# A change to a kernel

A Trainium2 kernel in raw Bass for eight cores. Each change is traced through the code before it is run; then its result is given, and at the end why.

## The inputs

From the reference program:

~~~python
D_MODEL = 1024
BATCH = 1
SEQ = 512
DEPTH = 2
GRID_W = 64
HA = 8
DA = 64
QB = 128
T5_BUCKETS = 32
T5_MAX_DIST = 128
HB = 16
DB = D_MODEL // HB
NA_ROWS = 8
NA_COLS = 16
D_FF = 2816
PLE_DIM = 256
EPS = 1e-6
kernel_name = "hybrid_diffattn_natten_macaron_encoder"
_drawn_inputs = setup_inputs
def setup_inputs(seed: int = 0) -> dict:
    key = jax.random.key(seed)
    ks = jax.random.split(key, 24)
    n_a = (DEPTH + 1) // 2
    n_b = DEPTH // 2
    f32 = jnp.float32
    nrm = lambda k, shape, s: (jax.random.normal(k, shape, f32) * s)
    return {
        "x": nrm(ks[0], (BATCH, SEQ, D_MODEL), 1.0),
        "p": nrm(ks[1], (DEPTH, BATCH, SEQ, PLE_DIM), 1.0),
        "norm_gains": 1.0 + nrm(ks[2], (DEPTH, 4, D_MODEL), 0.02),
        "w_ffn_in": nrm(ks[3], (DEPTH, 2, D_MODEL, 2 * D_FF), D_MODEL ** -0.5),
        "w_ffn_out": nrm(ks[4], (DEPTH, 2, D_FF, D_MODEL), D_FF ** -0.5),
        "t5_table": nrm(ks[5], (T5_BUCKETS, HA), 0.1),
        "a_w_qkv": nrm(ks[6], (n_a, D_MODEL, 3 * D_MODEL), D_MODEL ** -0.5),
        "a_w_o": nrm(ks[7], (n_a, HA * 2 * DA, D_MODEL), D_MODEL ** -0.5),
        "a_q_gain": 1.0 + nrm(ks[8], (n_a, DA), 0.02),
        "a_k_gain": 1.0 + nrm(ks[9], (n_a, DA), 0.02),
        "a_lambda": nrm(ks[10], (n_a, 4, DA), 0.1),
        "a_subln_gain": 1.0 + nrm(ks[11], (n_a, 2 * DA), 0.02),
        "b_w_qkv": nrm(ks[12], (n_b, D_MODEL, 3 * D_MODEL), D_MODEL ** -0.5),
        "b_w_o": nrm(ks[13], (n_b, HB * DB, D_MODEL), D_MODEL ** -0.5),
        "b_q_gain": 1.0 + nrm(ks[14], (n_b, DB), 0.02),
        "b_k_gain": 1.0 + nrm(ks[15], (n_b, DB), 0.02),
        "b_rpb": nrm(ks[16], (n_b, HB, 2 * NA_ROWS - 1, 2 * NA_COLS - 1), 0.1),
        "w_ple_gate": nrm(ks[17], (DEPTH, D_MODEL, D_MODEL), D_MODEL ** -0.5),
        "b_ple_gate": nrm(ks[18], (DEPTH, D_MODEL), 0.01),
        "w_ple_proj": nrm(ks[19], (DEPTH, PLE_DIM, D_MODEL), PLE_DIM ** -0.5),
    }
def setup_inputs(seed=0):
    import zlib
    import numpy as np
    out = dict(_drawn_inputs(seed))
    spreads = {}
    factors = {'a_q_gain': 5.059,
     'a_k_gain': 4.429,
     'a_subln_gain': 4.496,
     'b_q_gain': 8.0,
     'b_k_gain': 8.0,
     'b_rpb': 20.034,
     'b_ple_gate': 38.0}
    for name, (base, spread) in spreads.items():
        noise = np.random.default_rng([zlib.crc32(name.encode()), seed]).standard_normal(out[name].shape)
        drawn = base * np.exp(spread * noise) if base else spread * noise
        out[name] = __import__('jax').numpy.asarray(drawn.astype(out[name].dtype))
    for name, factor in factors.items():
        out[name] = (out[name] * factor).astype(out[name].dtype)
    return out
~~~

## The kernel

This version passes the check below. Parts that the changes do not touch are left out, as marked.

~~~python
import math
from contextlib import ExitStack
import numpy as np
import concourse.bass as bass
from concourse import mybir
F32 = mybir.dt.float32
F32R = mybir.dt.float32r
ALU = mybir.AluOpType
ACT = mybir.ActivationFunctionType
CORES = 8
P = 128
D = 1024
S = 512
# ... lines 14 to 16 left out
GRID_W = 64
ROWS = S // GRID_W
# ... lines 19 to 24 left out
DT = D // P
FT = FF // P
PT = PLE // P
MASKED = -1e30
LAMBDA_INIT = 0.8 - 0.6 * math.exp(0.0)
OWN_C = GRID_W // CORES
LEFT_C = NA_COLS // 2
WIN_C = LEFT_C + OWN_C + NA_COLS // 2 - 1
W = ROWS * WIN_C
O = ROWS * OWN_C
# ... lines 35 to 40 stand in the diff
KQ = S + W
FULL, WIN, OWN = "full", "win", "own"
MODE_IN = [FULL, WIN, WIN]
WIDTH = {FULL: S, WIN: W}
MODE_NORM = [FULL, FULL, WIN, WIN, WIN, WIN]
SLOT = DT * P
RING, RING_WIN, SPARE = 4, 8, 7
LO_AHEAD, LO_AHEAD_GATE = 5, 4
IN2_FIRST = 6
# ... lines 50 to 53 left out
STEP = 256
# ... lines 55 to 57 left out
def _stage(key, sizes, raw):
    FIRST[key] = len(CHUNKS)
    for n in sizes:
        CHUNKS.append((n, raw))
for _l in range(2):
    for _j in range(2):
# ... lines 64 to 68 left out
        else:
            _stage(("out", _f), [b - a for a, b in zip(OUT_CUTS, OUT_CUTS[1:])] * DT, _raw)
# ... lines 71 to 76 left out
N_CHUNKS = len(CHUNKS)
# ... lines 78 to 88 left out
HI_COUNT = {}
for _n in range(N_SPLIT):
    if not CHUNKS[_n][1]:
        HI_COUNT[_n] = len(HI_COUNT) + 1
# ... lines 93 to 108 left out
PLACE, RAW_BEFORE, HI_BEFORE, TURN = [], [], [], []
_last, _turns = {}, {}
for _n in range(N_CHUNKS):
# ... lines 112 to 115 left out
    PLACE.append(_at)
# ... lines 117 to 142 left out
def trunk(nc, ins, out):
    base = (nc.sbuf_base + 31) // 32 * 32
    with ExitStack() as ctx:
        def sem(name):
            return ctx.enter_context(nc.semaphore(name))
        cursor = [base]
        def place(name, shape, dt, at=None):
            cur = cursor if at is None else at
            t = nc.alloc_sbuf_tensor_at(name, shape, dt, offset=cur[0])
            cur[0] += -(-int(np.prod(shape[1:])) * 4 // 32) * 32
            return t
        w_buf = []
        w_raw = []
        def triple(i, cur):
            at = [(cursor if cur is None else cur)[0] + SLOT * 4]
            w_raw.append([place(f"w_raw{i}_{part}", (P, SLOT), F32, at) for part in (1, 2)])
            w_buf.append([place(f"w_raw{i}", (P, SLOT), F32, cur),
                          place(f"w_hi{i}", (P, SLOT), F32R, cur),
                          place(f"w_lo{i}", (P, SLOT), F32R, cur)])
        for i in range(RING):
# ... lines 163 to 169 stand in the diff
        lam = place("lam", (P, 8), F32)
        pace = place("pace", (P, 1), F32)
        row_max = place("row_max", (P, 2, 2), F32)
        neg_max = place("neg_max", (P, 2, 2), F32)
        row_sum = place("row_sum", (P, 2, 2), F32)
        inv_sum = place("inv_sum", (P, 2, 2), F32)
        inv_tok = place("inv_tok", (P, 4), F32)
        own_sums = place("own_sums", (P, 2), F32)
        own_root = place("own_root", (P, 2), F32)
        own_y2 = place("own_y2", (P, 2), F32)
        own_inv = place("own_inv", (P, 2), F32)
        inv_rms = place("inv_rms", (P, S), F32)
# ... lines 182 to 187 stand in the diff
        x_lo = place("x_lo", (P, DT, S), F32R)
        for i in range(RING, RING_WIN):
            triple(i, extra)
        assert extra[0] == cursor[0]
        shared = cursor[0]
        c = [shared]
        act_hi = place("act_hi", (P, FT, S), F32R, c)
        act_lo = place("act_lo", (P, FT, S), F32R, c)
        tail = c[0]
        g_full = [place(f"g_full{i}", (P, S), F32, c) for i in range(2)]
        u_full = [place(f"u_full{i}", (P, S), F32, c) for i in range(2)]
# ... lines 199 to 201 left out
        lam_in = place("lam_in", (P, 4 * DH), F32, [shared + (2 * FT - 1) * S * 4])
        c = [shared]
        v_a = place("v_a", (P, 4, D), F32, c)
        o_a = place("o_a", (P, DT, W), F32, c)
        c = [shared + max(c[0] - shared, FT * W2 * 4 + (DT * W + DT * W2) * 4)]
# ... lines 207 to 209 left out
        k_hi = place("k_hi", (P, S), F32R, c)
        k_lo = place("k_lo", (P, S), F32R, c)
        q_hi = place("q_hi", (P, W), F32R, c)
        q_lo = place("q_lo", (P, W), F32R, c)
        s_a = [place(f"s_a{i}", (P, 2, S), F32, c) for i in range(2)]
# ... lines 215 to 218 left out
        c = [shared + (4 * D + DT * W2) * 4]
        bias_a = [place(f"bias_a{i}", (P, S), F32, c) for i in range(2)]
        assert c[0] <= shared + (FT * W2 + DT * W + DT * W2) * 4
        c = [shared]
        act_w = place("act_w", (P, FT, W2), F32R, c)
        c_own = [shared]
# ... lines 225 to 227 left out
        w_spare = [place(f"w_spare{i}", (P, SLOT), F32, c_own) for i in range(SPARE - 2)]
# ... lines 229 to 236 left out
        w_spare += [place(f"w_spare{i}", (P, SLOT), F32, own_at) for i in range(SPARE - 2, SPARE)]
# ... lines 238 to 255 left out
        q_sum = place("q_sum", (P, DT), F32, c)
        q_y2 = place("q_y2", (P, DT), F32, c)
        s_b = [place(f"s_b{i}", (P, FAST), F32, c) for i in range(2)]
        at_b = [place(f"at_b{i}", (P, 2, P), F32, c) for i in range(2)]
        o_b = place("o_b", (P, DT, P), F32, c)
        h_t = place("h_t", (P, HALF), F32, c)
        x_o = place("x_o", (P, DT, O), F32, c)
        p_o = place("p_o", (P, PT, O), F32, c)
        ends.append(c[0])
        assert max(ends) <= nc.sbuf_usable_end, (max(ends), nc.sbuf_usable_end)
# ... lines 266 to 273 stand in the diff
        w_in = {(i, part): sem(f"w_in{i}_{part}") for i in range(RING_WIN) for part in range(3)}
        w_in.update({("spare", i): sem(f"w_in_spare{i}") for i in range(SPARE)})
        own_consts_in = sem("own_consts_in")
        eps_set = sem("eps_set")
        warm_set = sem("warm_set")
        gains_scaled = sem("gains_scaled")
        lam_step = sem("lam_step")
        lam_exp = sem("lam_exp")
        v_half_done = sem("v_half_done")
        pads_set = sem("pads_set")
        hi_ready = sem("hi_ready")
        lo_pool = sem("lo_pool")
        lo_dve = sem("lo_dve")
# ... lines 287 to 337 left out
        for l in range(2):
# ... lines 339 to 345 left out
            X.append({n: sem(f"{n}_{'AB'[l]}") for n in names})
        def window(t):
            return t.rearrange("p (r c) -> p r c", c=GRID_W)[:, :, 0:WIN_C]
        def rows(t, cols):
            return t.rearrange("p (r c) -> p r c", c=cols)
# ... lines 351 to 354 left out
        def split_wait(eng, n):
            eng.wait_ge(lo_dve if n in BY_DVE else lo_pool, LO_COUNT[n])
        def raw_of(n):
            i, part = PLACE[n]
            if i == "spare":
                return w_spare[part][:]
            return w_buf[i][0][:] if part == 0 else w_raw[i][part - 1][:]
        class Ahead:
            hi = 0
            lo = 0
        def split_hi(act, upto):
            while Ahead.hi <= min(upto, N_SPLIT - 1):
                n = Ahead.hi
                Ahead.hi += 1
                if CHUNKS[n][1]:
                    continue
                i, size = PLACE[n][0], CHUNKS[n][0] * P
                act.wait_ge(w_in[PLACE[n]], 16 * TURN[n])
                if HI_BEFORE[n] is not None:
                    act.wait_ge(chunk_done, HI_BEFORE[n] + 1)
                act.copy(w_buf[i][1][:, 0:size], w_buf[i][0][:, 0:size]).then_inc(hi_ready, 1)
        def low(eng, n, done):
            i, size = PLACE[n][0], CHUNKS[n][0] * P
            eng.wait_ge(hi_ready, HI_COUNT[n])
# ... lines 379 to 384 stand in the diff
                Ahead.lo += 1
                if n in BY_DVE and not CHUNKS[n][1]:
                    low(dve, n, lo_dve)
        def ahead_of(n):
            if n < N_WIN - RING:
                return n + RING
            if N_WIN <= n < N_WIN + 3:
                return n + LO_AHEAD
            return n + RING_WIN - 1
        def weights_wait(pe, n):
            if CHUNKS[n][1]:
                pe.wait_ge(w_in[PLACE[n]], 16 * TURN[n])
            else:
                split_wait(pe, n)
        def block(pe, mode, bank, n, b, x, first, last):
            i = PLACE[n][0]
            cols = slice(b * P, (b + 1) * P)
            hi, lo = w_buf[i][1][:, cols], w_buf[i][2][:, cols]
            if mode == WIN:
                pe.matmul(ps[:, bank, 0:W2], hi, x[:, 0:W2], start=first, stop=False)
                return pe.matmul(ps[:, bank, 0:W], lo, x[:, 0:W], start=False, stop=last)
            block_high(pe, bank, n, b, x, first)
            return block_low(pe, bank, n, b, x, last)
        def block_high(pe, bank, n, b, x, first):
            hi = w_buf[PLACE[n][0]][1][:, b * P:(b + 1) * P]
            pe.matmul(ps[:, bank, :], hi, x[0], start=first, stop=False)
            pe.matmul(ps[:, bank, :], hi, x[1], start=False, stop=False)
        def block_low(pe, bank, n, b, x, last):
            lo = w_buf[PLACE[n][0]][2][:, b * P:(b + 1) * P]
            return pe.matmul(ps[:, bank, :], lo, x[0], start=False, stop=last)
        def side_copy(act, key, src):
# ... lines 416 to 422 left out
            act.copy(dst, src).then_inc(side_ready, 1)
# ... lines 424 to 445 left out
        def norm_act_high(act, nu, m):
            gain = gains[:, nu * DT + m:nu * DT + m + 1]
# ... lines 448 to 473 left out
        def norm_dve_low(dve, nu, m):
            n = nu * DT + m
            gain, src = gains[:, n:n + 1], h_of(nu)[:, m, :]
            hi, lo = x_parts(nu, m)
            dve.wait_ge(xh_ready, n + 1)
            dve.scalar_tensor_tensor(out=lo, in0=src, scalar=gain, in1=hi.bitcast(F32),
                                     op0=ALU.mult, op1=ALU.subtract).then_inc(xl_ready, 1)
            if nu == 1:
                dve.wait_ge(xwh_ready, m + 1)
                dve.scalar_tensor_tensor(out=rows(xw_a[:, m, W:W2], WIN_C), in0=window(src),
                                         scalar=gain,
                                         in1=rows(xw_a[:, m, 0:W].bitcast(F32), WIN_C),
                                         op0=ALU.mult, op1=ALU.subtract).then_inc(xwl_ready, 1)
# ... lines 487 to 509 left out
            dve.tensor_tensor(inv_rms[:, 0:n], a, b, ALU.mult).then_inc(inv_ready, 1)
            dve.wait_ge(inv_ready, 3 * nu + 3)
        def sum_bank(nu):
            return B_SUM_ATTN if nu in (1, 5) else B_SUM
        def norm_pe(pe, nu):
            n = WIDTH[MODE_NORM[nu]]
            if nu == 0:
                pe.wait_ge(consts_in, CONSTS)
            pe.wait_ge(sq_added, DT * (nu + 1))
            pe.matmul(ps[:, sum_bank(nu), 0:n], ones, sum_sq[:, 0:n], start=True, stop=True
# ... lines 520 to 526 stand in the diff
            if MODE_IN[f] == FULL:
                return act_hi[:, k, :], act_lo[:, k, :]
            return act_w[:, k, :]
        def act_parts(f, i):
            if MODE_IN[f] == FULL:
                return act_hi[:, i, :], act_lo[:, i, :]
            return act_w[:, i, 0:W], act_w[:, i, W:W2]
        def ffn_in_pe(pe, f):
            n0, nu, mode = FIRST["in", f], NU_IN[f], MODE_IN[f]
            def products(u, k0, k1):
                bank = (B_G, B_U)[u % 2] + u // 2 % 2
                for k in range(k0, k1):
# ... lines 539 to 542 left out
            elif IN_EARLY[f]:
                for k in range(DT - 1):
                    x_wait(pe, nu, k)
                    for u in IN_EARLY[f]:
                        if k == 0:
                            weights_wait(pe, n0 + u)
# ... lines 549 to 551 left out
                            elif bank in WO_BANK:
                                pe.wait_ge(h_new, H0["wo", 0] + WO_BANK.index(bank) + 1)
                        products(u, k, k + 1)
            x_wait(pe, nu, DT - 1)
            for u in range(2 if f == 0 else 0, 2 * FT):
                if u in IN_EARLY[f]:
                    mm = products(u, DT - 1, DT)
                elif f == 0 and u == 2:
                    weights_wait(pe, n0 + u)
# ... lines 561 to 563 left out
                else:
                    weights_wait(pe, n0 + u)
                    if u >= 4:
                        pe.wait_ge(scaled, f * 2 * FT + u - 3)
                    mm = products(u, 0, DT)
                mm.then_inc(chunk_done, 1)
                if f > 0 and u == 1:
                    norm_pe(pe, nu)
        def warm_pe(pe):
            pe.wait_ge(warm_set, 1)
            for _ in range(WARM):
                pe.matmul(ps[:, B_WARM, 0:P], inv_rms[:, 0:P], inv_rms[:, 0:P], start=True,
                          stop=True)
# ... lines 577 to 597 stand in the diff
        def ffn_in_act(act, f):
            n0, nu, mode = FIRST["in", f], NU_IN[f], MODE_IN[f]
            g_buf, u_buf = ffn_buffers(f)
            split_hi(act, n0 + (RING if f <= 1 else IN2_FIRST) - 1)
            norm_act_end(act, nu)
            act.preload_act_table_set("silu_and_others")
            def high(p):
                act.wait_ge(prod_ready, f * FT + p + 1)
                act.copy(act_parts(f, p)[0], u_buf[p % 2][:]).then_inc(act_hi_ready, 1)
            for p in range(FT):
                s, pair = p % 2, f * FT + p
                for part, bank in ((0, B_G + s), (1, B_U + s)):
# ... lines 610 to 613 left out
                    if part == 1 and p > 0:
                        high(p - 1)
                    split_hi(act, ahead_of(n0 + u))
                act.wait_ge(scaled, 2 * pair + 1)
                act.activation(g_buf[s][:], g_buf[s][:], ACT.Silu).then_inc(silu_ready, 1)
            high(FT - 1)
        def ffn_in_dve(dve, f):
# ... lines 621 to 623 left out
            if mode == WIN:
                split_lo(dve, n0 + RING - 1)
# ... lines 626 to 635 left out
            def rest(p):
                hi, lo = act_parts(f, p)
                dve.wait_ge(act_hi_ready, f * FT + p + 1)
                dve.tensor_tensor(lo, u_buf[p % 2][:], hi.bitcast(F32), ALU.subtract
                                  ).then_inc(act_lo_ready, 1)
            for p in range(FT):
# ... lines 642 to 644 left out
                for part, buf, bank in ((0, g_buf, B_G + s), (1, u_buf, B_U + s)):
# ... lines 646 to 655 left out
                    split_lo(dve, n0 + u + LO_AHEAD)
# ... lines 657 to 671 left out
        def lambda_dve(dve):
            dve.wait_ge(lam_exp, 1)
            dve.tensor_tensor(lam[:, 4:5], lam[:, 2:3], lam[:, 3:4], ALU.subtract
# ... lines 675 to 679 left out
        def ffn_out_pe(pe, f):
            n0, mode = FIRST["out", f], MODE_IN[f]
            for m in range(DT):
                for q in range(4):
                    n = n0 + 4 * m + q
                    weights_wait(pe, n)
# ... lines 686 to 697 left out
        def ffn_out_act(act, f):
            n0, nu, mode = FIRST["out", f], NU_IN[f] + 1, MODE_IN[f]
            for m in range(DT):
                n = n0 + 4 * m
                for q in range(4):
                    split_hi(act, ahead_of(n + q) - 2)
# ... lines 704 to 708 left out
                if f == 1 and m == DT // 2:
                    act.wait_ge(p_in[0], 16)
                    act.copy(pw[:, :, 0:W], p_raw[:]).then_inc(p_hi_ready, 1)
# ... lines 712 to 728 left out
        def ffn_out_dve(dve, f):
            n0, nu = FIRST["out", f], NU_IN[f] + 1
            for m in range(DT):
                split_lo(dve, n0 + 4 * m + RING_WIN - 3)
                residual_dve(dve, "out", f, m, B_OUT + m % 2, 0.5)
                norm_dve(dve, nu, m)
                if f == 1 and m == DT // 2:
                    dve.wait_ge(p_hi_ready, 1)
                    dve.tensor_tensor(pw[:, :, W:W2], p_raw[:], pw[:, :, 0:W].bitcast(F32),
                                      ALU.subtract).then_inc(p_lo_ready, 1)
        def gate_pe(pe):
            n0, nu = FIRST["proj", 0], 3
            pe.wait_ge(p_lo_ready, 1)
            for m in range(DT):
                n = n0 + m // 4
                if m % 4 == 0:
                    weights_wait(pe, n)
# ... lines 746 to 752 left out
            for m in range(DT):
                weights_wait(pe, n0 + m)
# ... lines 755 to 763 left out
        def gate_act(act):
            n0, nu = FIRST["gate", 0], 3
            for m in range(DT):
# ... lines 767 to 771 left out
                split_hi(act, n0 + 3 + m // 2)
# ... lines 773 to 777 left out
            for m in range(DT + 2):
# ... lines 779 to 788 left out
                if m < DT:
                    split_hi(act, ahead_of(n0 + m))
        def gate_dve(dve):
# ... lines 792 to 794 left out
            split_lo(dve, n0 + LO_AHEAD_GATE - 1)
# ... lines 796 to 803 left out
            for m in range(DT + 2):
# ... lines 805 to 816 left out
                split_lo(dve, n0 + m + LO_AHEAD_GATE)
        def wo_part(pe, m, k0, k1):
            w = raw_of(N_WO + m)
            if k0 == 0:
                weights_wait(pe, N_WO + m)
            for k in range(k0, k1):
# ... lines 823 to 832 left out
        def wo_pe(pe):
# ... lines 834 to 845 left out
            for m in range(WO_EARLY + 2, DT):
                before = WO_BANK.index(WO_BANK[m])
# ... lines 848 to 850 left out
        def wo_act(act):
            nu = 2
            for m in range(DT):
                act.wait_ge(h_new, H0["wo", 0] + m + 1)
                norm_act(act, nu, m)
                split_hi(act, N_WIN + min(m, RING))
        def wo_dve(dve):
            for m in range(DT + 1):
# ... lines 859 to 862 left out
                if m >= 2:
                    split_lo(dve, N_WIN + min(m - 1, RING))
        def kq_pe(pe, t, which):
            n0, x = KQV[0, "kq", t], X[0]
            n = n0 + which
            weights_wait(pe, n)
# ... lines 869 to 885 left out
        def v_sums(part, j):
            width = V_PARTS[0][part][1]
            at = j % 2 * width if width < S else 0
            return ps[:, V_BANKS[part][j], at:at + width]
        def v_cols(part):
            a, width = V_PARTS[0][part]
            return slice(a, a + width)
        def v_done(l, part):
            return KQV[l, "v", part] + V_PARTS[l][part][1] // P
        def values_pe(pe, part, tiles, done=True):
            n0, width = KQV[0, "v", part], V_PARTS[0][part][1]
            per = SLOT // width
            chunks = range(DT // per)
            def products(c, j):
                _, hi, lo = w_buf[PLACE[n0 + c][0]]
                for kk in range(per):
# ... lines 902 to 904 left out
                    cols = slice(kk * width, (kk + 1) * width)
                    dst = v_sums(part, j)
                    pe.matmul(dst, a, hi[:, cols], start=k == 0, stop=False)
                    pe.matmul(dst, b, hi[:, cols], start=False, stop=False)
                    mm = pe.matmul(dst, a, lo[:, cols], start=False, stop=k == DT - 1)
                return mm
            if width == S:
                for c in chunks:
                    weights_wait(pe, n0 + c)
                    for j in tiles:
# ... lines 915 to 917 left out
            for j in tiles:
                for c in chunks:
                    weights_wait(pe, n0 + c)
                    mm = products(c, j)
                    if done and j == tiles[-1]:
# ... lines 923 to 925 left out
        INV_COLS = ([slice(j * P, (j + 1) * P) for j in range(4)],
                    [slice(0, P), slice(P, P + O), slice(P - O, P + O)])
        def turn_inv_pe(pe, l):
            pe.wait_ge(inv_ready, 3 * (4 * l + 1) + 3)
            for j, cols in enumerate(INV_COLS[l]):
                mm = pe.transpose(ps[0:cols.stop - cols.start, 2, j * P:(j + 1) * P],
                                  inv_rms[:, cols], ident)
# ... lines 933 to 963 left out
        K_WIDTH = (S, W)
        def head_sums_pe(pe, l, t):
            x, (_, sq, _) = X[l], qk_of(l, t)
# ... lines 967 to 971 left out
            if l == 0:
                pe.matmul(ps[:, 2, :], head_ones, sq[:, 0:S], start=True, stop=True)
                mm = pe.matmul(ps[:, 3, 0:W], head_ones, sq[:, S:KQ], start=True, stop=True)
# ... lines 975 to 977 left out
        def head_sums_of(l):
            return ps_flat[:, 2 * S:2 * S + (KQ, W)[l]]
        def head_square_act(act, l, t):
            x, (qk, sq, _) = X[l], qk_of(l, t)
            act.wait_ge(x["taken"], (2, 1)[l] * (t + 1))
            act.activation(sq[:], qk[:], ACT.Square).then_inc(x["head_sq"], 1)
        def head_rsqrt_act(act, l, t):
            x, (_, sq, y2) = X[l], qk_of(l, t)
# ... lines 986 to 992 left out
        def head_newton_dve(dve, l, t):
            x, (_, sq, y2) = X[l], qk_of(l, t)
# ... lines 995 to 1001 left out
        def take_a_dve(dve, t, which):
            x, n = X[0], KQV[0, "kq", t]
            if which == 0:
# ... lines 1005 to 1007 left out
                dve.tensor_tensor(qk_a[t % 2][:, 0:S], ps[:, 0, :], inv_rms[:], ALU.mult
                                  ).then_inc(x["taken"], 1)
            else:
                q = qk_a[t % 2][:, S:KQ]
# ... lines 1012 to 1017 left out
        def head_gains_a_dve(dve, t):
            x, (qk, sq, _) = X[0], qk_of(0, t)
            for cols, g in ((slice(0, S), 1), (slice(S, KQ), 0)):
                dve.scalar_tensor_tensor(out=qk[:, cols], in0=qk[:, cols],
                                         scalar=head_gains[:, g:g + 1], in1=sq[:, cols],
                                         op0=ALU.mult, op1=ALU.mult).then_inc(x["qk_normed"], 1)
        def qk_high_act(act, t):
            x = X[0]
            act.wait_ge(x["qk_normed"], 2 * t + 2)
            act.copy(k_hi[:], qk_a[t % 2][:, 0:S]).then_inc(x["qk_hi_ready"], 1)
            act.copy(q_hi[:], qk_a[t % 2][:, S:KQ]).then_inc(x["qk_hi_ready"], 1)
        def qk_low_dve(dve, t):
            x = X[0]
            dve.wait_ge(x["qk_hi_ready"], 2 * t + 2)
            dve.tensor_tensor(k_lo[:], qk_a[t % 2][:, 0:S], k_hi[:].bitcast(F32), ALU.subtract
                              ).then_inc(x["qk_lo_ready"], 1)
            dve.tensor_tensor(q_lo[:], qk_a[t % 2][:, S:KQ], q_hi[:].bitcast(F32), ALU.subtract
                              ).then_inc(x["qk_lo_ready"], 1)
        def scores_a_pe(pe, t, i):
# ... lines 1037 to 1045 left out
            cols = slice(i * QT, (i + 1) * QT)
            for n, (q, k) in enumerate(((q_hi, k_hi), (q_hi, k_lo), (q_lo, k_hi))):
                for c in range(2):
                    part = slice(c * DH, (c + 1) * DH)
                    mm = pe.matmul(ps[0:QT, 4 + 2 * i + c, :], q[part, cols], k[part, :],
# ... lines 1051 to 1066 left out
        def load_bias_a(eng, t, i):
            eng.dma_start(bias_a[i][0:QTP, :], ins["bias_a"][t, i]).then_inc(bias_a_in[i], 16)
# ... lines 1069 to 1077 left out
        def weigh_a_dve(dve, t, i):
# ... lines 1079 to 1086 left out
            dve.scalar_tensor_tensor(out=buf[0:QT, 0, :], in0=buf[0:QT, 0, :],
                                     scalar=inv_sum[0:QT, i, 0:1], in1=buf[0:QT, 1, :],
                                     op0=ALU.mult, op1=ALU.subtract).then_inc(x["a_ready"], 1)
# ... lines 1090 to 1096 left out
        def turned_a_act(act, t, i):
            x = X[0]
            act.wait_ge(x["t_done"], 2 * t + i + 1)
            act.copy(at_a[:, :, i * QT:(i + 1) * QT],
# ... lines 1101 to 1109 left out
        def output_a_act(act, t):
# ... lines 1111 to 1114 left out
            act.copy(o_raw[:], ps[:, 5, 0:W]).then_inc(x["o_copied"], 1)
# ... lines 1116 to 1175 left out
        def attention_a_act(act):
# ... lines 1177 to 1179 left out
            split_hi(act, n0 + 2)
# ... lines 1181 to 1183 left out
            split_hi(act, n0 + 3)
            side_q_act(act, 0)
            head_square_act(act, 0, 0)
            for n in range(KQV[0, "v", 0], v_done(0, 0)):
                split_hi(act, n + 2)
            values_act(act, 0)
            head_rsqrt_act(act, 0, 0)
            split_hi(act, KQV[0, "kq", 1] + 3)
# ... lines 1192 to 1194 left out
            for n in range(KQV[0, "v", 1], v_done(0, 1)):
                split_hi(act, n + 2)
            values_act(act, 1)
            for t in range(DT):
                split_hi(act, min(kq_ahead(t), N_WO - 1))
# ... lines 1200 to 1215 left out
                split_hi(act, min(kq_ahead(t) + 1, N_WO - 1) if t + 1 < DT else N_WIN)
                output_a_act(act, t)
            o_rsqrt_act(act, DT - 1)
        def attention_a_dve(dve):
# ... lines 1220 to 1250 left out
            split_lo(dve, N_WIN)
# ... lines 1252 to 1255 left out
        def key_b_pe(pe, t):
            n, x = KQV[1, "k", t], X[1]
            weights_wait(pe, n)
# ... lines 1259 to 1262 left out
            w = raw_of(n)
# ... lines 1264 to 1271 left out
        def values_proj_b_pe(pe, part):
            n0, (first, second) = KQV[1, "v", part], V_BANKS_B[part]
            for c in range(DT // 2):
                weights_wait(pe, n0 + c)
                for kk in range(2):
                    k, w = 2 * c + kk, raw_of(n0 + c)[:, kk * HALF:(kk + 1) * HALF]
# ... lines 1278 to 1283 left out
        def queries_b_pe(pe):
            pe.wait_ge(own_x_ready, DT)
            for k in range(DT):
                n = KQV[1, "q", 0] + k
                weights_wait(pe, n)
# ... lines 1289 to 1349 left out
        def head_gains_b_dve(dve, t):
            x, (kr, sq, _) = X[1], qk_of(1, t)
# ... lines 1352 to 1354 left out
        def scores_b_pe(pe, t):
# ... lines 1356 to 1361 left out
            for c in range(2):
                part = slice(c * DH, (c + 1) * DH)
# ... lines 1364 to 1399 left out
        def turned_b_act(act, t):
            x, b = X[1], t % 2
            act.wait_ge(x["t_done"], t + 1)
            act.copy(at_b[b][:], ps[:, 6 + b, 0:2 * P].rearrange("p (k q) -> p k q", k=2)
                     ).then_inc(x["at_ready"], 1)
        def values_b_pe(pe, t):
# ... lines 1406 to 1409 left out
            half, pair = divmod(t, 4)
            part = slice(pair // 2 * O, (pair // 2 + 1) * O)
            pe.matmul(ps[:, 3, b * P:(b + 1) * P], v_b[:, t * P:(t + 1) * P], at_b[b][:, 0, :],
                      start=True, stop=False)
            pe.matmul(ps[:, 3, b * P:(b + 1) * P], v_b2[part, half, pair % 2 * P:(pair % 2 + 1) * P],
                      at_b[b][part, 1, :], start=False, stop=True).then_inc(x["pv_done"], 1)
        def output_b_act(act, t):
            x, b = X[1], t % 2
            act.wait_ge(x["pv_done"], t + 1)
            for c in range(2):
                part = slice(c * DH, (c + 1) * DH)
                act.copy(o_b[part, t, 0:O], ps[part, 3, b * P + c * O:b * P + (c + 1) * O]
# ... lines 1422 to 1486 left out
        def own_block(pe, n, at, bank, width, x, first, last):
            for half in range(2):
                a = at + half * width
                mm = pe.matmul(ps[half * O:(half + 1) * O, bank, 0:width], x,
                               raw_of(n)[:, a:a + width], start=first, stop=last)
# ... lines 1492 to 1505 left out
        def own_norm_dve(dve, i):
            dve.wait_ge(ht_turned, i + 1)
            turned = ps[:, T_TURN, :].rearrange("p (j h t) -> p h j t", h=2, t=O)
            gain = gains[:, (6 + i) * DT:(7 + i) * DT].rearrange("p (h j o) -> p h j o", h=2, o=1)
# ... lines 1510 to 1542 left out
        def own_wo_pe(pe, k):
# ... lines 1544 to 1547 left out
            weights_wait(pe, n)
            own_block(pe, n, 0, T_WO, HALF, o_b[:, k, 0:O], k == 0, k == DT - 1
                      ).then_inc(chunk_done, 1)
        def own_residual_pe(pe):
            pe.wait_ge(h_own_ready, 1)
            for m in range(DT):
                half, j = divmod(m, DT // 2)
                pe.matmul(ps[half * O:(half + 1) * O, T_WO, j * P:(j + 1) * P], h_own[:, m, :],
                          ident, start=False, stop=False)
        def own_pe(pe):
# ... lines 1558 to 1562 left out
            for s, (_, n) in enumerate(STEPS):
# ... lines 1564 to 1566 left out
                for k in range(DT):
# ... lines 1568 to 1570 left out
                    if k % per == 0:
                        weights_wait(pe, c)
# ... lines 1573 to 1581 left out
            for n in range(FT):
                tile, half = divmod(n, 2)
                if n == DT:
                    own_act_turn_pe(pe, len(STEPS) - 1)
                weights_wait(pe, n0 + n)
                pe.wait_ge(own_act_ready, tile * P // STEP + 1)
                own_block(pe, n0 + n, 0, T_OUT, HALF, act_o[:, tile, half * O:(half + 1) * O],
# ... lines 1589 to 1591 left out
            for e in range(PT):
                weights_wait(pe, n0 + e)
# ... lines 1594 to 1599 left out
            for k in range(DT):
                weights_wait(pe, n0 + k)
                own_block(pe, n0 + k, 0, T_GATE, HALF, x_o[:, k, :], k == 0, k == DT - 1
                          ).then_inc(chunk_done, 1)
        def own_act(act):
            act.wait_ge(chunk_done, FIRST["wo", 1] + DT)
            act.copy(h_t[:], ps[:, T_WO, :]).then_inc(ht_ready, 1)
# ... lines 1607 to 1609 left out
            def turned(s):
                n = STEPS[s][1]
                act.wait_ge(own_act_turned, s + 1)
                act.copy(act_o[:, STEP // P * s:STEP // P * s + n // P, :],
                         ps[:, T_ACT[s % 2], 0:n].rearrange("p (e q) -> p e q", q=P)
                         ).then_inc(own_act_ready, 1)
            for s, (_, n) in enumerate(STEPS):
# ... lines 1617 to 1628 left out
        def own_dve(dve):
            own_norm_dve(dve, 0)
            for s, (_, n) in enumerate(STEPS):
# ... lines 1632 to 1643 left out
            halves = [slice(part * STEP, (part + 1) * STEP) for part in range(2)]
            for part, cols in enumerate(halves):
                dve.scalar_tensor_tensor(out=g_own[part][:], in0=ps[:, T_GATE, cols],
                                         scalar=own_inv[:, 1:2], in1=gate_row[:, cols],
                                         op0=ALU.mult, op1=ALU.add).then_inc(own_z, 1)
            for part, cols in enumerate(halves):
                dve.wait_ge(own_sig, part + 1)
                dve.tensor_tensor(act_t[part][:], g_own[part][:], ps[:, T_PROJ, cols], ALU.mult
                                  ).then_inc(own_t, 1)
                dve.wait_ge(own_t, part + 1)
                dve.tensor_tensor(h_t[:, cols], h_t[:, cols], act_t[part][:], ALU.add
                                  ).then_inc(own_out, 1)
# ... lines 1656 to 1676 stand in the diff
            act.wait_ge(consts_in, CONSTS)
            ffn_in_act(act, 0)
            ffn_out_act(act, 0)
            attention_a_act(act)
            wo_act(act)
            ffn_in_act(act, 1)
            ffn_out_act(act, 1)
            gate_act(act)
            ffn_in_act(act, 2)
# ... lines 1686 to 1689 left out
        def _(sp):
            def stream(n):
                size, before = CHUNKS[n][0] * P, RAW_BEFORE[n]
                if n == N_WO + RING:
                    sp.wait_ge(chunk_done, N_WO)
                if n == N_WIN + RING + 2:
                    sp.wait_ge(chunk_done, N_WIN)
                    sp.wait_ge(h_new, H0["wo", 0] + DT)
                if PLACE[n][0] == "spare" and TURN[n] == 1:
                    sp.wait_ge(chunk_done, N_ATTN)
                    sp.wait_ge(h_new, H0["out", 2] + DT)
                elif before is not None and not CHUNKS[before][1] and PLACE[n][1] == 0:
                    split_wait(sp, before)
                elif before is not None:
# ... lines 1704 to 1713 stand in the diff
            sp.dma_start(gate_bias[:], ins["gate_bias"]).then_inc(consts_in, 16)
            sp.dma_start(head_gains[:, 0:5], ins["head_gains"]).then_inc(consts_in, 16)
            sp.dma_start(lam_in[:], ins["lam"].to_broadcast((P, 4 * DH))).then_inc(consts_in, 16)
            for n in range(RING, N_CHUNKS):
                stream(n)
                if n == N_WIN + RING_WIN:
                    sp.dma_start(p_raw[:], ins["p_0"]).then_inc(p_in[0], 16)
                    sp.dma_start(p_o[:], ins["p_1"]).then_inc(p_in[1], 16)
                if n == FIRST["out", 2] + RING_WIN:
                    sp.wait_ge(chunk_done, FIRST["out", 2])
                    sp.dma_start(bias_b[:], ins["bias_b"]).then_inc(bias_b_in, 16)
                    sp.dma_start(pair_ones[:], ins["pairs"]).then_inc(own_consts_in, 16)
                    for half in range(2):
                        sp.dma_start(gate_row[half * O:(half + 1) * O, :],
                                     ins["gate_row"][half:half + 1, :].to_broadcast((O, HALF))
                                     ).then_inc(own_consts_in, 16)
            for part in range(2):
                cols = slice(part * STEP, (part + 1) * STEP)
                sp.wait_ge(own_out, part + 1)
                sp.dma_start(out[:, cols], h_t[:, cols]).then_inc(out_stored, 16)
            sp.wait_ge(out_stored, 32)
        @blk.gpsimd
        def _(pool):
# ... lines 1737 to 1741 left out
            for b in range(2):
                pool.memset(s_b[b][:], 0.0)
            pool.wait_ge(chunk_done, FIRST["in", 2])
            pool.memset(x_f[:, :, W:XF], 0.0).then_inc(pads_set, 1)
            pool.wait_ge(h_new, H0["out", 2] + DT)
            pool.tensor_copy(h_own[:].rearrange("p m (r c) -> p m r c", c=OWN_C),
                             h_w[:].rearrange("p m (r c) -> p m r c", c=WIN_C)
                             [:, :, :, LEFT_C:LEFT_C + OWN_C]).then_inc(h_own_ready, 1)
        @blk.vector
# ... lines 1751 to 1764 stand in the diff
                    split_lo(dve, 2)
            split_lo(dve, 3)
            ffn_in_dve(dve, 0)
            ffn_out_dve(dve, 0)
            attention_a_dve(dve)
            wo_dve(dve)
            ffn_in_dve(dve, 1)
            ffn_out_dve(dve, 1)
            gate_dve(dve)
# ... lines 1774 to 1778 left out
        def _(pe):
# ... lines 1780 to 1795 left out
def token_order(core):
    tokens = np.arange(S)
# ... lines 1798 to 1800 left out
def t5_bucket(rel):
    half = T5_BUCKETS // 2
    exact = half // 2
    n = np.abs(rel)
    large = exact + (np.log(np.maximum(n, 1).astype(np.float32) / exact)
                     / np.float32(math.log(T5_MAX_DIST / exact)) * (half - exact)).astype(np.int32)
    return np.where(rel > 0, half, 0) + np.where(n < exact, n, np.minimum(large, half - 1))
def position_bias(table, core):
    order = token_order(core)
    queries = order.reshape(ROWS, GRID_W)[:, 0:WIN_C].reshape(2, QT)
    bucket = t5_bucket(order[None, None, :] - queries[:, :, None])
    bias = np.zeros((HA, 2, QTP, S), np.float32)
    bias[:, :, 0:QT] = table[bucket].transpose(3, 0, 1, 2)
    return bias
def neighbourhood_bias(rpb, core):
    bias = np.full((HB, ROWS, OWN_C, ROWS, WIN_C), MASKED, np.float32)
    for j in range(OWN_C):
        for r in range(ROWS):
# ... lines 1819 to 1822 left out
            if core == MIRRORED:
                end = GRID_W - start - first_column(core)
                bias[:, ROWS - 1 - r, OWN_C - 1 - j, :, end - NA_COLS:end] = part[:, ::-1, ::-1]
# ... lines 1826 to 1828 left out
    return np.ascontiguousarray(bias.reshape(DT, 2 * O, W).transpose(1, 0, 2))
def kernel(x, p, norm_gains, w_ffn_in, w_ffn_out, t5_table, a_w_qkv, a_w_o, a_q_gain, a_k_gain,
# ... lines 1831 to 1834 left out
    def arr(a):
        return np.ascontiguousarray(np.asarray(a))
    def tiles(a, n):
        return arr(a.reshape(n, P, -1).transpose(1, 0, 2))
    def out_tiles(w, kt):
        mt = w.shape[1] // P
        return w.reshape(kt, P, mt, P).transpose(2, 1, 0, 3).reshape(mt, P, kt * P)
    stream = np.zeros((N_CHUNKS, P, SLOT), np.float32)
    def put(n, blocks):
        stream[n, :, 0:blocks.shape[1]] = blocks
    for l in range(2):
        for j in range(2):
# ... lines 1847 to 1849 left out
            w = np.asarray(w_ffn_in)[l, j].reshape(DT, P, 2, FT, P).transpose(3, 2, 1, 0, 4)
            for n, blocks in enumerate(w.reshape(2 * FT, P, DT * P)):
                put(FIRST["in", f] + n, blocks)
            for m, blocks in enumerate(out_tiles(np.asarray(w_ffn_out)[l, j], FT)):
# ... lines 1854 to 1856 left out
        qkv = np.asarray((a_w_qkv, b_w_qkv)[l])[0]
# ... lines 1858 to 1865 left out
        v = qkv[:, 2 * D:].reshape(DT, P, D)
        for part, (a, width) in enumerate(V_PARTS[l]):
            per = SLOT // width
            cols = v[:, :, a:a + width].reshape(DT // per, per, P, width).transpose(0, 2, 1, 3)
            for c, blocks in enumerate(cols):
                put(KQV[l, "v", part] + c, blocks.reshape(P, SLOT))
        if l == 1:
            continue
        for m, blocks in enumerate(out_tiles(np.asarray(a_w_o)[0], DT)):
            put(FIRST["wo", l] + m, blocks)
        proj = out_tiles(np.asarray(w_ple_proj)[l], PT)
        for n in range(2):
            put(FIRST["proj", l] + n, np.concatenate(list(proj[4 * n:4 * n + 4]), 1))
        for m, blocks in enumerate(out_tiles(np.asarray(w_ple_gate)[l], DT)):
            put(FIRST["gate", l] + m, blocks)
    for key, w in (("wo", b_w_o[0]), ("proj", w_ple_proj[1]), ("gate", w_ple_gate[1])):
        for k, rows_ in enumerate(np.asarray(w).reshape(-1, P, D)):
            put(FIRST[key, 1] + k, rows_)
    w = np.asarray(w_ffn_in)[1, 1].reshape(DT, P, 2, 2, HID)
    for i, (a, n) in enumerate(STEPS):
        cols = w[..., a:a + n].transpose(0, 1, 3, 2, 4).reshape(DT, P, 4 * n)
        per = STEP // n
        for c, blocks in enumerate(cols.reshape(DT // per, per, P, 4 * n).transpose(0, 2, 1, 3)):
            put(FIRST["in", 3] + DT * i + c, blocks.reshape(P, SLOT))
    w = np.asarray(w_ffn_out)[1, 1].reshape(2, OWN_TILES, P, D).transpose(1, 0, 2, 3)
# ... lines 1891 to 1897 stand in the diff
             for g in (a_q_gain, a_k_gain, b_q_gain, b_k_gain)]
    shared["head_gains"] = arr(np.stack(twice + [np.asarray(a_subln_gain)[0]], 1))
    shared["lam"] = arr(np.asarray(a_lambda)[0].reshape(1, 4 * DH))
    eye = np.eye(P, dtype=np.float32)
    pairs = np.kron(np.ones((2, 2), np.float32), np.eye(O, dtype=np.float32))
    heads = np.kron(np.eye(2, dtype=np.float32), np.ones((DH, DH), np.float32))
    shared["consts"] = arr(np.concatenate([eye, np.ones((P, P), np.float32), heads], 1))
    shared["pairs"] = arr(pairs)
    maps = []
    for core in range(CORES):
        order = token_order(core)
        def rolled(a):
# ... lines 1910 to 1916 stand in the diff
        own_p["bias_a"] = position_bias(np.asarray(t5_table), core)
        maps.append({f"in_{name}": a for name, a in {**shared, **own_p}.items()})
    nc = bacc.Bacc("TRN2", target_bir_lowering=False, num_devices=1)
    ins = {}
    for name, a in maps[0].items():
        ins[name[3:]] = nc.dram_tensor(name, a.shape, mybir.dt.from_np(a.dtype),
                                       kind="ExternalInput").ap()
    out = nc.dram_tensor("out_dram", (P, HALF), F32, kind="ExternalOutput").ap()
    trunk(nc, ins, out)
    r = run_bass_kernel_spmd(nc, maps, core_ids=list(range(CORES)))
    got = np.stack([r.results[core]["out_dram"] for core in range(CORES)])
    got = got.reshape(CORES, 2, ROWS, OWN_C, HALF)
    got[MIRRORED] = got[MIRRORED, :, ::-1, ::-1].copy()
    return arr(got.transpose(2, 0, 3, 1, 4)).reshape(1, S, D)
~~~

## The check

Each version is built for the chip and then run in the instruction-level simulator with its race detector on. The run must end, and the outputs must be finite and agree with the reference within bounds. A version can fail by a data race, a semaphore race, a deadlock, NaN or inf, wrong values, a read of memory that it has not written, or a refusal by the build. The simulator fills memory that was never written with NaN and refuses most reads of bytes that still belong to an earlier tile.

## Change 1, to the kernel above

~~~diff
--- before.py
+++ after.py
@@ -35,6 +35,7 @@
 W2 = 2 * W
 FAST = 256
 XF = 3 * O
+X_PIECES = ((0, 1), (1, 2), (2, 4), (4, 6), (6, 8))
 ROWS_T = ROWS // 2
 QT = ROWS_T * WIN_C
 QTP = 96
@@ -163,7 +164,6 @@
             triple(i, None)
         consts = place("consts", (P, 3 * P), F32)
         ident, ones, head_ones = (consts[:, i * P:(i + 1) * P] for i in range(3))
-        gains = place("gains", (P, 8 * DT), F32)
         gate_bias = place("gate_bias", (P, DT), F32)
         head_gains = place("head_gains", (P, 8), F32)
         eps = place("eps", (P, 2), F32)
@@ -182,6 +182,8 @@
         sum_sq = place("sum_sq", (P, S), F32)
         square = [place(f"square{i}", (P, S), F32) for i in range(2)]
         side = [place(f"side{i}", (P, W), F32) for i in range(N_SIDE)]
+        x_first = place("x_first", (P, 8 * DT + S), F32, [cursor[0]])
+        gains = place("gains", (P, 8 * DT), F32)
         extra = [cursor[0]]
         h = place("h", (P, DT, S), F32)
         x_hi = place("x_hi", (P, DT, S), F32R)
@@ -266,8 +268,10 @@
         ps = ctx.enter_context(nc.psum_tensor("ps", [P, 8, S], F32))
         ps_flat = ps[:].rearrange("p b s -> p (b s)")
         consts_in = sem("consts_in")
-        gains_in = sem("gains_in")
-        x_in = [sem(f"x_in{m}") for m in range(DT // 2)]
+        x_in = [sem(f"x_in{i}") for i in range(len(X_PIECES))]
+        early_in = [sem(f"early_in{u}") for u in range(2)]
+        hi_half = sem("hi_half")
+        lo_half = sem("lo_half")
         p_in = [sem(f"p_in{i}") for i in range(2)]
         bias_a_in = [sem(f"bias_a_in{i}") for i in range(2)]
         bias_b_in = sem("bias_b_in")
@@ -379,6 +383,30 @@
             eng.tensor_tensor(w_buf[i][2][:, 0:size], w_buf[i][0][:, 0:size],
                               w_buf[i][1][:, 0:size].bitcast(F32), ALU.subtract
                               ).then_inc(done, 1)
+        def x_landed(eng, m):
+            i = [a for a, _ in X_PIECES].index(m) if m in [a for a, _ in X_PIECES] else None
+            if i is not None:
+                eng.wait_ge(x_in[i], 16)
+        EARLY = (slice(0, SLOT // 2), slice(SLOT // 2, SLOT))
+        def early_hi(act, u, half):
+            raw, hi, _ = w_buf[PLACE[u][0]]
+            if half == 0:
+                act.wait_ge(early_in[u], 16)
+            else:
+                act.wait_ge(w_in[PLACE[u]], 16)
+                Ahead.hi = u + 1
+            act.copy(hi[:, EARLY[half]], raw[:, EARLY[half]]
+                     ).then_inc(hi_ready if half else hi_half, 1)
+        def early_lo(dve, u, half):
+            raw, hi, lo = w_buf[PLACE[u][0]]
+            if half == 0:
+                dve.wait_ge(hi_half, u + 1)
+            else:
+                dve.wait_ge(hi_ready, HI_COUNT[u])
+                Ahead.lo = u + 1
+            cols = EARLY[half]
+            dve.tensor_tensor(lo[:, cols], raw[:, cols], hi[:, cols].bitcast(F32), ALU.subtract
+                              ).then_inc(lo_dve if half else lo_half, 1)
         def split_lo(dve, upto):
             while Ahead.lo <= min(upto, N_SPLIT - 1):
                 n = Ahead.lo
@@ -520,7 +548,7 @@
                       ).then_inc(sq_summed, 1)
         NU_IN = [0, 2, 4]
         IN_EARLY = [(), (0, 2, 1), (0, 2, 1)]
-        WARM, B_WARM = 14, 7
+        WARM, B_WARM = 20, 7
         def ffn_buffers(f):
             return (g_full, u_full) if MODE_IN[f] == FULL else (g_win, u_win)
         def act_of(f, k):
@@ -577,21 +605,32 @@
         def first_two_pe(pe):
             n0, nu, banks = FIRST["in", 0], 0, (B_G, B_U)
             def high(u, k0, k1):
-                pe.wait_ge(hi_ready, HI_COUNT[n0 + u])
+                if k0 < DT // 2:
+                    pe.wait_ge(hi_half, u + 1)
+                else:
+                    pe.wait_ge(hi_ready, HI_COUNT[n0 + u])
                 for k in range(k0, k1):
                     x_wait(pe, nu, k)
                     block_high(pe, banks[u], n0 + u, k, x_of(nu, k), k == 0)
             def lows(u, k0, k1):
-                weights_wait(pe, n0 + u)
+                if k0 < DT // 2:
+                    pe.wait_ge(lo_half, u + 1)
+                else:
+                    weights_wait(pe, n0 + u)
                 for k in range(k0, k1):
                     mm = block_low(pe, banks[u], n0 + u, k, x_of(nu, k), k == DT - 1)
                 return mm
-            high(0, 0, 4)
-            lows(0, 0, 4)
-            high(0, 4, 6)
-            high(1, 0, 6)
-            lows(0, 4, 6)
-            lows(1, 0, 6)
+            high(0, 0, 1)
+            lows(0, 0, 1)
+            high(0, 1, 2)
+            high(1, 0, 2)
+            lows(0, 1, 2)
+            lows(1, 0, 2)
+            for a, b in ((2, 4), (4, 6)):
+                high(0, a, b)
+                high(1, a, b)
+                lows(0, a, b)
+                lows(1, a, b)
             for u in range(2):
                 high(u, 6, DT)
                 lows(u, 6, DT).then_inc(chunk_done, 1)
@@ -1656,21 +1695,20 @@
         blk = ctx.enter_context(nc.Block())
         @blk.scalar
         def _(act):
-            act.dma_start(gains[:], ins["gains"]).then_inc(gains_in, 16)
-            for m in range(0, DT, 2):
-                act.dma_start(h[:, m:m + 2, :], ins["x"][:, m:m + 2, :]).then_inc(x_in[m // 2], 16)
+            act.dma_start(x_first[:], ins["x"][:, 0:8 * DT + S]).then_inc(x_in[0], 16)
+            for (m, end), landed in zip(X_PIECES[1:], x_in[1:]):
+                act.dma_start(h[:, m:end, :], ins["x"][:, 8 * DT + m * S:8 * DT + end * S]
+                              .rearrange("p (m s) -> p m s", s=S)).then_inc(landed, 16)
             act.preload_act_table_set("natural_log_exp_and_others")
-            act.wait_ge(gains_in, 16)
+            halves = {0: (0, 0), 1: (1, 0), 3: (0, 1), 5: (1, 1)}
             for m in range(DT):
-                act.wait_ge(x_in[m // 2], 16)
+                x_landed(act, m)
                 norm_act_high(act, 0, m)
-                if m == 0:
-                    split_hi(act, 0)
-                if m == 5:
-                    split_hi(act, 1)
+                if m in halves:
+                    early_hi(act, *halves[m])
             for m in range(DT):
                 norm_act_square(act, 0, m)
-                if m == 1:
+                if m == 0:
                     split_hi(act, 2)
             split_hi(act, 3)
             act.wait_ge(eps_set, 1)
@@ -1704,10 +1742,15 @@
                     sp.wait_ge(chunk_done, before + 1)
                 sp.dma_start(raw_of(n)[:, 0:size], ins["w"][n, :, 0:size]
                              ).then_inc(w_in[PLACE[n]], 16)
-            stream(0)
-            sp.wait_ge(x_in[0], 16)
-            stream(1)
-            sp.wait_ge(x_in[DT // 2 - 1], 16)
+            def early(u, half):
+                sp.dma_start(raw_of(u)[:, EARLY[half]], ins["w"][u, :, EARLY[half]]
+                             ).then_inc(w_in[PLACE[u]] if half else early_in[u], 16)
+            early(0, 0)
+            early(1, 0)
+            sp.wait_ge(x_in[1], 16)
+            early(0, 1)
+            early(1, 1)
+            sp.wait_ge(x_in[3], 16)
             stream(2)
             stream(3)
             sp.dma_start(consts[:], ins["consts"]).then_inc(consts_in, 16)
@@ -1751,14 +1794,12 @@
         def _(dve):
             dve.memset(eps[:], EPS).then_inc(eps_set, 1)
             dve.memset(inv_rms[:, 0:P], 0.0).then_inc(warm_set, 1)
-            dve.wait_ge(gains_in, 16)
+            halves = {0: (0, 0), 1: (1, 0), 3: (0, 1), 5: (1, 1)}
             for m in range(DT):
-                dve.wait_ge(x_in[m // 2], 16)
+                x_landed(dve, m)
                 norm_dve_low(dve, 0, m)
-                if m == 1:
-                    split_lo(dve, 0)
-                if m == 5:
-                    split_lo(dve, 1)
+                if m in halves:
+                    early_lo(dve, *halves[m])
             for m in range(DT):
                 norm_dve_add(dve, 0, m)
                 if m == 0:
@@ -1891,7 +1932,7 @@
     for n, rows_ in enumerate(w.reshape(FT, P, D)):
         put(FIRST["out", 3] + n, rows_)
     shared = {"w": stream}
-    shared["gains"] = arr(np.asarray(norm_gains).reshape(8 * DT, P).T)
+    gains = np.asarray(norm_gains).reshape(8 * DT, P).T
     shared["gate_bias"] = arr(np.asarray(b_ple_gate)[0].reshape(DT, P).T)
     shared["gate_row"] = arr(np.asarray(b_ple_gate)[1].reshape(2, HALF))
     twice = [np.concatenate([np.asarray(g)[0]] * 2)
@@ -1910,7 +1951,8 @@
             return a[:, order]
         def columns(a, c, n):
             return a.reshape(a.shape[0], ROWS, GRID_W)[:, :, c:c + n].reshape(a.shape[0], -1)
-        own_p = {"x": tiles(rolled(np.asarray(x)[0].T), DT)}
+        x_rows = tiles(rolled(np.asarray(x)[0].T), DT).reshape(P, DT * S)
+        own_p = {"x": arr(np.concatenate([gains, x_rows], 1))}
         own_p["p_0"] = tiles(columns(rolled(np.asarray(p)[0, 0].T), 0, WIN_C), PT)
         own_p["p_1"] = tiles(columns(rolled(np.asarray(p)[1, 0].T), LEFT_C, OWN_C), PT)
         own_p["bias_b"] = neighbourhood_bias(np.asarray(b_rpb)[0], core)
~~~

### Trace

1. Hunks in order.
- `X_PIECES`: five pieces, (0,1) (1,2) (2,4) (4,6) (6,8).
- SBUF: `gains` moves next to `h`; a new name `x_first` of 8*DT+S = 576 floats starts at the address of `gains`.
- Semaphores: `gains_in` goes, `x_in` has 5 entries, and `early_in[2]`, `hi_half` and `lo_half` are new.
- New helpers `x_landed`, `early_hi`, `early_lo`.
- `WARM` 14 to 20 in bank 7.
- `first_two_pe`: new order and half-chunk waits on banks B_G and B_U.
- ACT block: packed first DMA, four half splits. SP block: four half DMAs. DVE block: the matching half subtractions.
- Host: `gains` is concatenated in front of `x`.

2. Addresses. Call the cursor before `x_first` A. `x_first` is given a fresh list `[cursor[0]]`, so the cursor stays at A. `gains` takes A..A+256, since 64 floats are 256 bytes, a multiple of 32. Then `extra = [cursor[0]]` and `h` both start at A+256. `x_first` spans A..A+2304: columns 0:64 are exactly `gains`, and columns 64:576 are A+256..A+2304, exactly `h[:, 0, :]` (2048 bytes). Do the window triples, which reuse the area, overwrite `gains`? They start at `extra` = A+256, so no. Four triples of 3*1024*4 bytes are 49152, and h, x_hi and x_lo are 3*8*512*4 = 49152, so the assert still holds. The total is unchanged because `gains` only moved.

3. Data under the alias. The host array is [P, 64 + 4096]. `x_rows` is `(P, DT, S)` flattened, so tile m sits at 64 + m*512. The first DMA brings gains and tile 0. The second reads 576:1088 as [P,1,512] into `h[:, 1:2, :]`; the middle piece (4,6) reads 2112:3136 into [P,2,512]; the last reads 3136:4160, the end of the array. Every byte of `gains` and `h` is written. They are read under other names than `x_first`, but these are fixed-address tensors with the same dtype and row layout, so the bytes are the written ones. Gains column nu*8+m matches the earlier `.reshape(8 * DT, P).T`.

4. Who waits for these bytes? ACT and DVE each call `x_landed` at m = 0,1,2,4,6 and meet x_in[0..4] at 16. m = 3, 5 and 7 are covered by the pieces waited for at 2, 4 and 6. `gains` is covered by x_in[0], awaited by both engines before the first norm. Each x_in entry has one DMA, so 16 means all of it landed; the Trainium skill's DMA page says only the full 16 means that. Uses of `gains_in` in unprinted lines cannot be seen.

5. Half chunks in flight. For u = 0, half 0 increments `early_in[0]` and half 1 increments `w_in[PLACE[0]]`. Could one wait be met by mixed completions of two DMAs? The semaphores differ, so no. `early_hi(act, 0, 0)` waits `early_in[0]` and copies columns 0:512; `early_hi(act, 0, 1)` waits `w_in` at 16 and copies 512:1024. The chunk is DT*P = 1024 = SLOT wide, so both halves make all of it. `w_in[PLACE[0]]` receives one 16 for turn 1, as before, so later TURN values stand.

6. Counts. ACT order: m=0 gives hi_half 1, m=1 gives hi_half 2, m=3 gives hi_ready 1, m=5 gives hi_ready 2. HI_COUNT[0] = 1 and HI_COUNT[1] = 2 match. Ahead.hi is 2 afterwards, so `split_hi(act, 2)` starts at chunk 2. DVE: m=0 lo_half 1, m=1 lo_half 2, m=3 lo_dve 1, m=5 lo_dve 2, with Ahead.lo 2. The definition of `BY_DVE` is unprinted; the removed `split_lo(dve, 0)` and `split_lo(dve, 1)` are consistent with chunks 0 and 1 being the DVE's, but the line is not visible.

7. PE by hand. `high(0,0,1)` waits hi_half 1, then x_wait k=0, and starts B_G. `lows(0,0,1)` waits lo_half 1. `high(0,1,2)` does k=1; `high(1,0,2)` waits hi_half 2 and starts B_U once, at k=0. `lows(0,1,2)` and `lows(1,0,2)` follow. The middle trip (2,4) has k0=2 < 4 and reads blocks 2 and 3, columns 256:512, inside half 0. The trip (4,6) has k0=4, so it takes hi_ready and `weights_wait`, which cover columns 512 on. The last is `high(u,6,8)` and `lows(u,6,8)` with stop at k=7. Each bank gets every k once for all three products, with one start. Low products read x[0] after x_wait for the same k was passed in `high`. chunk_done still rises once each for chunks 0 and 1.

8. Can this wait in a circle? SP issues early(0,0) and early(1,0) with no wait. x_in[1] comes from a DMA issued by ACT before any ACT wait, so SP then issues the second halves. ACT at m=3 needs the second half of chunk 0, and SP needs only x_in[1] for it. SP then waits x_in[3], whose DMA was also already issued. DVE m=1 needs ACT's xh_ready 2, and early_lo(1,0) needs ACT's hi_half 2 after it. PE needs only ACT and DVE, and neither of the printed loops waits for PE. No circle appears.

9. Reuse of slot 0. Chunk 4 is streamed after `split_wait(sp, 0)`, lo_dve at LO_COUNT[0]. Is the half-0 reader finished? On DVE the half-0 subtraction precedes the half-1 one, and the skill's PSUM page calls the VectorE queue strict FIFO. ACT's half-0 copy ended before hi_half, which DVE waited for; its half-1 copy before hi_ready. The slot's high part is rewritten only after `chunk_done`, and PE passed hi_half, lo_half, hi_ready and lo_dve before that.

10. Warm matmuls. Six more write bank 7 from `inv_rms[:, 0:P]`, set to 0.0 under `warm_set`. The later DVE write of inv_rms follows a PE sum that comes after them on the in-order MATMUL queue.

11. Semaphore total: minus 1, plus 1, plus 4, net four more. The full count is unprinted, and 256 exist; the printed w_in set is 31.

12. Weighing. No fault is met in the printed lines. The riskiest access is `gains` and `h[:, 0, :]` read under names other than `x_first`; it is closed by `place("x_first", ..., [cursor[0]])` giving exact coincidence, and by the x_in[0] wait on both engines. Next is the half-chunk reads by PE, closed by `k0 < DT // 2` matching EARLY. Small doubt remains over unprinted lines. The forecast is a pass.

Verdict before the run: it passes the check (chance of passing: 88 in 100).

### Result

The version read memory that it had not written, or went out of bounds.

~~~text
RuntimeError: Attempt to read data for sbuf tensor h_93 (id: 50) accessed memory that's potentially conflicting with
  - x_first_91 (line 152, 
~~~

## Trying a fix

The message, cut after "line 152,", says that a read of `h_93` met bytes that conflict with `x_first_91`. Line 152 is likely the allocation in `place`. `x_first` starts at A and holds 576 floats; `gains` is A..A+256 and `h` starts at A+256, so the first DMA writes `gains` and `h[:, 0, :]` under the name `x_first`. The bytes are right, but they belong to another tensor when `norm_dve_low` or ACT's norm reads `h`; the `x_in[0]` wait cannot change that. The `x_first` placement and its DMA set this off, and `gains` has the same slip. A repair must give writer and readers one tensor. Making `gains` and `h` views of `x_first` keeps the packed DMA, where two DMAs would undo it.

~~~diff
--- before.py
+++ after.py
@@ -183,8 +183,8 @@
         square = [place(f"square{i}", (P, S), F32) for i in range(2)]
         side = [place(f"side{i}", (P, W), F32) for i in range(N_SIDE)]
-        x_first = place("x_first", (P, 8 * DT + S), F32, [cursor[0]])
-        gains = place("gains", (P, 8 * DT), F32)
-        extra = [cursor[0]]
-        h = place("h", (P, DT, S), F32)
+        extra = [cursor[0] + 8 * DT * 4]
+        x_first = place("x_first", (P, 8 * DT + DT * S), F32)
+        gains = x_first[:, 0:8 * DT]
+        h = x_first[:, 8 * DT:8 * DT + DT * S].rearrange("p (m s) -> p m s", s=S)
         x_hi = place("x_hi", (P, DT, S), F32R)
         x_lo = place("x_lo", (P, DT, S), F32R)
@@ -1696,5 +1696,6 @@
         @blk.scalar
         def _(act):
-            act.dma_start(x_first[:], ins["x"][:, 0:8 * DT + S]).then_inc(x_in[0], 16)
+            act.dma_start(x_first[:, 0:8 * DT + S], ins["x"][:, 0:8 * DT + S]
+                          ).then_inc(x_in[0], 16)
             for (m, end), landed in zip(X_PIECES[1:], x_in[1:]):
                 act.dma_start(h[:, m:end, :], ins["x"][:, 8 * DT + m * S:8 * DT + end * S]
~~~

All five loads and every read of `gains` or `h` now name one tensor, so the conflict should go. It takes 4160*4 = 16640 bytes, the old 256 + 16384, and `extra` stays at A+256, so the assert holds. The new risks are left-out lines that need `h` or `gains` as a tensor rather than a view, and ownership counted per tensor when window triples overwrite the `h` part while `gains` is still read. A fault in the half chunks may also have been hidden. Chance of passing: 82 in 100.

The patched version passed the check.

The run confirms that one tensor behind both views ends the refusal; it was not run on a chip. The patch only quiets the check: the program moves the same bytes to the same addresses under the same waits, and it keeps the packed load. The forecast's worry about left-out uses of `h` and `gains` did not come true. That `gains` alone would have been refused is not proven, since one run tested both views together.

## Why change 1 failed

The rule comes from the stated check: most reads of bytes that still belong to another tensor are refused, whatever the address and the wait. Before the change DMAs wrote `gains[:]` and `h[:, m:m + 2, :]` under the names that were read. In the printed code the alias coincides exactly and both engines wait for the full 16, so this fault would not harm a chip (not run).

On a chip. Only the checker objects to this; by the code and the pages no harm to the result on a chip follows (not run).

The trace in hindsight. Step 3 went wrong: "these are fixed-address tensors with the same dtype and row layout, so the bytes are the written ones." It saw the different names and answered with addresses, which the check's ownership rule does not accept. Step 12 repeated this, closing the access by "exact coincidence". The printed lines sufficed to find it.

Step 9 leaned on strict FIFO for the half-0 subtraction having finished before the later one signals. The Trainium skill's VectorE page warns that its DRAIN is not a data-visibility fence, but that warning is about a following operation that reads what the previous one wrote, which is not the case here. The patched version keeps this order unchanged.

The arithmetic recounts correctly: 49152 bytes on both sides of the assert, pieces ending at 4160, 31 `w_in` semaphores, and four semaphores more overall.

To carry over. When one DMA is made to fill two adjacent buffers through an overlapping allocation, check that each later read uses the tensor that was written or a view of it. Equal addresses and a correct wait do not satisfy this simulator's ownership check.
